# A change to a kernel

A Trainium2 kernel in Tile for eight cores. Each change is traced through the code before it is run; then its result is given, and at the end why.

## The inputs

From the reference program:

~~~python
D_MODEL = 1024
BATCH = 1
SEQ = 512
DEPTH = 2
N_MIXERS = 2
N_SSD = (DEPTH + 1) // 2
N_GMLP = DEPTH // 2
SSD_EXPAND = 2
SSD_INNER = SSD_EXPAND * D_MODEL
SSD_HEADDIM = 64
SSD_HEADS = SSD_INNER // SSD_HEADDIM
SSD_GROUPS = 8
SSD_STATE = 128
SSD_CONV_DIM = SSD_INNER + 2 * SSD_GROUPS * SSD_STATE
SSD_IN_DIM = 2 * SSD_INNER + 2 * SSD_GROUPS * SSD_STATE + SSD_HEADS
CONV_K = 4
CHUNK = 128
DT_MIN = 0.001
DT_MAX = 0.1
GMLP_INNER = 2 * D_MODEL
GMLP_GROUPS = 16
GMLP_GROUP_DIM = GMLP_INNER // GMLP_GROUPS
GMLP_CHUNK = 128
FFN_DIM = int(math.ceil((8 * D_MODEL / 3) / 256) * 256)
PLE_DIM = 256
RMS_EPS = 1e-6
LN_EPS = 1e-5
kernel_name = 'hybrid_ssd_gmlp_trunk'
_first_inputs = setup_float32
_narrow_inputs = setup_float32
~~~

The reference program's inputs, by name, type and shape, before any split over the cores:

~~~text
x: bfloat16 [1, 512, 1024]
p: bfloat16 [2, 1, 512, 256]
norm_mix: bfloat16 [2, 1024]
norm_ffn: bfloat16 [2, 1024]
ssd_w_in: bfloat16 [1, 1024, 6176]
ssd_conv_w: bfloat16 [1, 4, 4096]
ssd_conv_b: bfloat16 [1, 4096]
ssd_dt_bias: bfloat16 [1, 32]
ssd_a_log: bfloat16 [1, 32]
ssd_d: bfloat16 [1, 32]
ssd_norm_w: bfloat16 [1, 2048]
ssd_w_out: bfloat16 [1, 2048, 1024]
gmlp_w_in: bfloat16 [1, 1024, 4096]
gmlp_b_in: bfloat16 [1, 4096]
gmlp_ln_w: bfloat16 [1, 2048]
gmlp_ln_b: bfloat16 [1, 2048]
gmlp_w_s: bfloat16 [1, 16, 128, 128]
gmlp_b_s: bfloat16 [1, 16, 128]
gmlp_w_out: bfloat16 [1, 2048, 1024]
ffn_w_gate: bfloat16 [2, 1024, 2816]
ffn_w_up: bfloat16 [2, 1024, 2816]
ffn_w_down: bfloat16 [2, 2816, 1024]
ple_w_proj: bfloat16 [2, 256, 1024]
ple_norm: bfloat16 [2, 1024]
ple_gate_norm: bfloat16 [2, 1024]
ple_w_gate: bfloat16 [2, 1024, 1024]
final_norm: bfloat16 [1024]
~~~

## The kernel

This version passes the check below. Parts that the changes do not touch are left out, as marked.

~~~python
from concourse import mybir
import concourse.bass as bass
BF = mybir.dt.bfloat16
HF = mybir.dt.float16
F32 = mybir.dt.float32
ALU = mybir.AluOpType
ACT = mybir.ActivationFunctionType
AX = mybir.AxisListType
G = [list(range(8))]
W8 = ("core_a", "core_b", "hbm")
NP = 2
BUFS = {"esq": 1, "ew": 1, "ot": 1, "rws": 1, "sqx": 1, "rwf": 1, "sg": 3}
ROW_TILES = ("esq", "ew", "rws", "rwf", "a2s", "nsq", "nhw", "nrs", "hns")
SSD_TILES = ("sqx", "rh", "dtv", "dtn", "cbm", "wm", "xd", "xe", "bt", "sd", "g", "y1", "gs", "gss", "gn")
HOP = 0.12
class Steps:
    def __init__(self):
        self.free = {"PE": 0.3, "DVE": 0.3, "ACT": 0.3, "POOL": 1.3, "DMA": 1.2}
        self.writes, self.live, self.done = {}, [], {}
        self.end, self.cols, self.ticks, self.log = 0.0, {}, {}, []
    def pe_rate(self, t):
        k = int(t / 3.413)
        if self.cols.get(k - 1, 0) < 3060:
            return 1200.0
        return 2400.0 if self.cols.get(k - 2, 0) < 3060 else 1950.0
    def span(self, ap):
        dims = ap.ap
        width = dims[0][0] or 1
        lo = ap.offset % width if isinstance(ap.offset, int) else 0
        return lo, lo + sum((n - 1) * st for st, n in dims[1:]) + 1
    def ready(self, ap):
        lo, hi = self.span(ap)
        w = self.writes.get(ap.name, {})
        if (lo, hi) in w:
            return w[lo, hi]
        return max((t for (a, b), t in w.items() if a < hi and b > lo), default=0.0)
    def note(self, eng, op, outs, ins, dur=None, after=0.0):
        n = outs[0].free_size()
        dep = max([self.ready(a) for a in ins] + [0.0])
        t = max(self.free[eng], dep + HOP if dep else 0.0, after)
        if eng == "PE":
            n = ins[-1].free_size() if op == "matmul" else n
            if str(ins[0].dtype).endswith("32"):
                n *= 4
            dur = max(n / self.pe_rate(t), 0.026)
            k = int(t / 3.413)
            self.cols[k] = self.cols.get(k, 0) + n
        elif eng == "DVE":
            dur = 0.07 + n * (0.00105 if op in ("tensor_tensor", "scalar_tensor_tensor", "tensor_copy") else 0.0008)
        elif eng == "ACT":
            dur = 0.17 + n * 0.0007
        elif eng == "POOL":
            dur = 0.51 + 0.15 * (n - 1) if outs[0].ap[0][1] <= 128 and n <= 2 else 0.14 + n * 0.0017
        self.free[eng] = t + dur
        self.end = max(self.end, t + dur)
        for o in outs:
            self.writes.setdefault(o.name, {})[self.span(o)] = t + dur
    def move(self, dst, src, nbytes, rate, lat, after=0.0):
        t = max(self.free["DMA"], after)
        if src is not None:
            t = max(t, self.ready(src) + 0.45)
        self.free["DMA"] = t + nbytes / rate
        self.end = max(self.end, self.free["DMA"] + lat)
        self.writes.setdefault(dst.name, {})[self.span(dst)] = self.free["DMA"] + lat
    def add(self, gen, prio):
        self.live.append([gen, prio, self.free["PE"], None])
    def fire(self, name, lat=0.0):
        self.done[name] = self.end + HOP
    def run(self):
        while self.live:
            for th in self.live:
                if th[3] is not None and th[3] in self.done:
                    th[2], th[3] = max(th[2], self.done[th[3]]), None
            free = [th for th in self.live if th[3] is None]
            now = max(self.free["PE"], min(th[2] for th in free))
            th = min((th for th in free if th[2] <= now), key=lambda th: (th[1], th[2]))
            self.end = th[2]
            try:
                r = next(th[0])
            except StopIteration:
                self.live.remove(th)
                continue
            if isinstance(r, str):
                th[3] = r
                continue
            th[2] = self.end + HOP if r[1] else now
            if len(r) > 2:
                th[1] = r[2]
class Engine:
    def __init__(self, steps, real, eng):
        self.steps, self.real, self.eng, self.last = steps, real, eng, None
    def __getattr__(self, op):
        f = getattr(self.real, op)
        def call(*a, **k):
            r = f(*a, **k)
            self.last = r
            if op in ("dma_start", "partition_id", "preload_act_table", "preload_act_table_set", "memset", "affine_select"):
                return r
            aps = [x for x in list(a) + [v for n, v in k.items() if n not in ("out", "accum_out")] if hasattr(x, "free_size")]
            outs = [k[n] for n in ("out", "accum_out") if n in k]
            if "out" not in k:
                outs, aps = [aps[0]] + outs, aps[1:]
            if op == "bn_aggr" or op == "bn_stats":
                self.steps.note(self.eng, op, outs, aps, after=self.steps.free[self.eng])
            else:
                self.steps.note(self.eng, op, outs, aps)
            return r
# ... lines 108 to 124 left out
def kernel(tc, ins, outs):
    nc = tc.nc
    E = Steps()
    V, S, P, T = (Engine(E, r, e) for r, e in ((nc.vector, "DVE"), (nc.scalar, "ACT"), (nc.gpsimd, "POOL"), (nc.tensor, "PE")))
    out = outs[0]
    def dep(later, earlier):
        tc.add_manual_dep(
            later.ins,
            earlier.ins.name,
            mybir.DependencyInfo(mybir.DependencyClass.Sync, mybir.DependencyReason.DATA),
            reason="issue order",
        )
# ... lines 137 to 140 left out
    ):
# ... lines 142 to 144 left out
        tmp0 = tmp_cm.__enter__()
        class wk:
            @staticmethod
            def tile(shape, dt, name):
                return (tmp0 if name in SSD_TILES else common if name in ROW_TILES else late_cm[1]).tile(shape, dt, name=name, bufs=BUFS.get(name, 2))
        early_cm = tc.sbuf_pool(name="early", bufs=1)
        ep = early_cm.__enter__()
        def ct(shape, dt=BF, name=None):
            return pools[-1].tile(shape, dt, name=name)
        def et(shape, dt=BF, name=None):
            return ep.tile(shape, dt, name=name)
        def pt(shape, dt=F32, tag="a", name="pa"):
            return ps.tile(shape, dt, tag=tag, name=name, bufs={"a": 4, "t": 2, "s": 2}[tag])
        xr = et([128, 4, 1024], name="xr")
        xin = ins["x"][0].rearrange("(j p) d -> p j d", p=128)
        r2 = lambda a: a.rearrange("l (k c) -> (l k) c", c=128)
        onesf = ct([128, 128], name="onesf")
        V.memset(onesf[:], 1.0)
        warm = ct([128, 256], name="warm")
        V.memset(warm[:], 0.0)
        ident = ct([128, 128], name="ident")
        P.affine_select(out=ident[:], in_=onesf[:], pattern=[[-1, 128]], compare_op=ALU.is_equal, fill=0.0, base=0, channel_multiplier=1)
        def D(out, in_):
            r = nc.sync.dma_start(out=out, in_=in_)
            n = out.partition_size() * out.free_size() * 2
            run = in_.ap[-1][1] * 2
            E.move(out, None, n, 335e3 if run >= 512 else 180e3, 0.9, E.free["PE"] if E.live else 0.0)
            return r
        vr0 = ct([8, 128], name="vr0")
        vr1 = ct([22, 128], name="vr1")
        vr2 = ct([68, 128], name="vr2")
        hv = ct([128, 3, 4], name="hv")
        D(out=xr[:, 0:2, :], in_=xin[:, 0:2, :])
        S.dma_start(out=vr0[:], in_=r2(ins["norm_mix"][0:1, :]))
        S.dma_start(out=hv[:, 1, :], in_=ins["ssd_a_log"][0:1, :].to_broadcast((128, 4)))
        S.dma_start(out=hv[:, 0, :], in_=ins["ssd_dt_bias"][0:1, :].to_broadcast((128, 4)))
# ... lines 181 to 188 left out
        for m in range(2):
            D(out=vr1[4 * m : 4 * m + 4, :], in_=cw[:, bass.ds(pid * 256 + 128 * m, 128)])
        D(out=xr[:, 2:4, :], in_=xin[:, 2:4, :])
        for m in range(2):
            D(out=vr1[8 + 4 * m : 12 + 4 * m, :], in_=cw[:, bass.ds(pid * 128 + 2048 + 1024 * m, 128)])
        wb = et([128, 8, 128], name="wb")
        D(out=wb[:], in_=w_in[:, bass.ds(pid * 128 + 4096, 128)].rearrange("(k p) c -> p k c", p=128))
        D(out=vr1[16:18, :], in_=r2(ins["ssd_conv_b"][:, bass.ds(pid * 256, 256)]))
        D(out=vr1[18:20, :], in_=ins["ssd_conv_b"].rearrange("l (b c) -> (l b) c", c=1024)[2:4, bass.ds(pid * 128, 128)])
        D(out=vr1[20:22, :], in_=r2(ins["ssd_norm_w"]))
        wc = et([128, 8, 128], name="wc")
        D(out=wc[:], in_=w_in[:, bass.ds(pid * 128 + 5120, 128)].rearrange("(k p) c -> p k c", p=128))
        D(out=hv[:, 2, :], in_=ins["ssd_d"][0:1, :].to_broadcast((128, 4)))
        wz = et([128, 8, 256], name="wz")
        D(out=wz[:], in_=w_in[:, bass.ds(pid * 256, 256)].rearrange("(k p) c -> p k c", p=128))
        wo = et([128, 2, 1024], name="wo")
        D(out=wo[:], in_=ins["ssd_w_out"][0].rearrange("(m p) c -> p m c", p=128))
        xo = et([16, 4, 1024], name="xo")
        D(out=xo[:], in_=ins["x"][0].rearrange("(j c i) d -> i j c d", j=4, c=8)[:, :, bass.ds(pid, 1), :].rearrange("i j c d -> i j (c d)"))
        D(out=vr2[0:8, :], in_=r2(ins["norm_mix"][1:2, :]))
        D(out=vr2[8:24, :], in_=r2(ins["norm_ffn"]))
        D(out=vr2[24:40, :], in_=r2(ins["ple_norm"]))
        D(out=vr2[40:56, :], in_=r2(ins["ple_gate_norm"]))
        D(out=vr2[56:64, :], in_=ins["final_norm"][:].rearrange("(k c) -> k c", c=128))
        D(out=vr2[64:66, :], in_=r2(ins["gmlp_b_in"][:, bass.ds(pid * 256, 256)]))
        D(out=vr2[66:68, :], in_=r2(ins["gmlp_ln_w"]))
        po = et([16, 2, 4, 256], name="po")
        for l in range(2):
            D(out=po[:, l], in_=ins["p"][l, 0].rearrange("(j c i) d -> i j c d", j=4, c=8)[:, :, bass.ds(pid, 1), :].rearrange("i j c d -> i j (c d)"))
        tri = ct([128, 128], name="tri")
        P.affine_select(out=tri[:], in_=onesf[:], pattern=[[1, 128]], compare_op=ALU.is_ge, fill=0.0, base=0, channel_multiplier=-1)
        stri = ct([128, 128], name="stri")
        P.affine_select(out=stri[:], in_=onesf[:], pattern=[[-1, 128]], compare_op=ALU.is_gt, fill=0.0, base=0, channel_multiplier=1)
        mhalf = ct([128, 64], F32, name="mhalf")
        V.memset(mhalf[:], -0.5)
        def rsqrt(dst, src):
            p, n = src.shape
            P.tensor_tensor(dst, src, mhalf[0:p, 0:n], ALU.pow)
        wg, wu, wd, wpg, wpp = [], [], [], [], []
        def load_ffn(l):
            g = ct([128, 8, 352], name=f"wg{l}")
            d1 = nc.sync.dma_start(out=g[:], in_=ins["ffn_w_gate"][l].rearrange("(k p) c -> p k c", p=128))
            u = ct([128, 8, 352], name=f"wu{l}")
            nc.sync.dma_start(out=u[:], in_=ins["ffn_w_up"][l].rearrange("(k p) c -> p k c", p=128))
            d = ct([128, 3, 1024], name=f"wd{l}")
            nc.sync.dma_start(out=d[:, 0:2, :], in_=ins["ffn_w_down"][l][0:256, :].rearrange("(k p) c -> p k c", p=128))
            nc.sync.dma_start(out=d[0:96, 2, :], in_=ins["ffn_w_down"][l][256:352, :])
            wg.append(g), wu.append(u), wd.append(d)
        def load_ple(l):
            pp = ct([128, 2, 1024], name=f"wpp{l}")
            nc.sync.dma_start(out=pp[:], in_=ins["ple_w_proj"][l].rearrange("(k p) c -> p k c", p=128))
            pg = ct([128, 8, 1024], name=f"wpg{l}")
            for q in range(2):
                nc.sync.dma_start(out=pg[:, 4 * q : 4 * q + 4, :], in_=ins["ple_w_gate"][l].rearrange("(k p) c -> p k c", p=128)[:, 4 * q : 4 * q + 4, :])
            wpp.append(pp), wpg.append(pg)
        gw = []
        load_ffn(0)
# ... lines 246 to 256 left out
        for q in range(NP):
            for s in range(4):
                if s < 2:
                    a2a_d[s, q] = ct([128, 8, 256], HF if s == 0 else BF, name=f"a2a{s}_{q}")
                    ag_d[s, q] = ct([128, 8, 8, 32], HF, name=f"ag{s}_{q}")
                    shared += [a2a_d[s, q][:], ag_d[s, q][:]]
                else:
                    a2a_d[s, q], ag_d[s, q] = a2a_d[1, q], ag_d[s - 2, q]
            st_d[q] = ct([128, 8, 12], F32, name=f"st{q}")
            shared.append(st_d[q][:])
            for j in range(2):
                fin_d[q, j] = ag_d[0, q][:].rearrange("p r o t -> p (r o t)").bitcast(BF)[:, 1024 * j : 1024 * j + 1024]
        with tc.collective(replica_groups=G, shared_outs=shared, sems=11 * NP) as cc:
            sems = list(cc.sems)
            def send(dst, src, **kw):
                sem = sems.pop(0)
                n = dst.partition_size() * dst.free_size() * (4 if str(dst.dtype).endswith("32") else 2)
                E.move(dst, src, n, 360e3, 0.45)
                inc = cc.remote_dma_broadcast_einops(dst, src, remote_sem=sem, **kw)
                cc.wait_inc(sem, inc, acquire=[dst])
            pwm = pt([128, 256], F32, "s", "pss")
            for i in range(13):
                T.matmul(pwm[:], onesf[:], warm[:], start=True, stop=True)
            identf = ct([128, 128], F32, name="identf")
            V.tensor_copy(identf[:], ident[:])
            identh = ct([128, 128], HF, name="identh")
            V.tensor_copy(identh[:], ident[:])
            nm0 = ct([128, 8], F32, name="nm0")
            pv = pt([128, 8], BF, "t", "pt")
            T.transpose(pv[:], vr0[:], ident[0:8, 0:8])
            V.tensor_copy(nm0[:], pv[:])
            vec1 = ct([128, 22], F32, name="vec1")
            vec = ct([128, 68], F32, name="vec")
            nmix = [nm0[:], vec[:, 0:8]]
            nffn = [vec[:, 8:16], vec[:, 16:24]]
            nple = [vec[:, 24:32], vec[:, 32:40]]
            nplg = [vec[:, 40:48], vec[:, 48:56]]
            nfin = vec[:, 56:64]
            def vecs(dst, src):
                n = dst.shape[1]
                pv = pt([128, n], BF, "t", "pt")
                T.transpose(pv[:], src[:], ident[0:n, 0:n])
                V.tensor_copy(dst[:], pv[:])
            hnT = et([128, 8, 512], HF, name="hnT")
            pre = et([128, 4, 515], HF, name="pre")
            V.memset(pre[:, :, 0:3], 0.0)
            rsb = et([128, 512], F32, name="rsb")
            ssx = ct([128, 4], F32, name="ssx")
            rsx = ct([128, 4], F32, name="rsx")
            def x_stats(q):
                for j in (2 * q, 2 * q + 1):
                    sqx = wk.tile([128, 1024], BF, name="sqx")
                    S.activation(sqx[:], xr[:, j, :], ACT.Square, accum_out=ssx[:, j : j + 1])
            def x_half(q):
                for k2 in range(4):
                    px = pt([128, 2, 256], BF, "t", "pt")
                    for kk in range(2):
                        k = 2 * k2 + kk
                        for jj in range(2):
                            T.transpose(px[:, kk, 128 * jj : 128 * jj + 128], xr[:, 2 * q + jj, 128 * k : 128 * k + 128], ident[:])
                    for kk in range(2):
                        k = 2 * k2 + kk
                        if kk and q:
                            S.activation(hnT[:, k, 256 * q : 256 * q + 256], px[:, kk, :], ACT.Copy, scale=nmix[0][:, k : k + 1])
                        else:
                            V.tensor_scalar(hnT[:, k, 256 * q : 256 * q + 256], px[:, kk, :], nmix[0][:, k : k + 1], None, ALU.mult)
                    yield 0.4, 0
            def x_rs(q):
                sl = slice(2 * q, 2 * q + 2)
                V.tensor_scalar(rsx[:, sl], ssx[:, sl], 1.0 / 1024, 1e-6, ALU.mult, ALU.add)
                rsqrt(rsx[:, sl], rsx[:, sl])
            def x_rsb(q):
                pb = pt([128, 256], F32, "s", "pss")
                for jj in range(2):
                    T.matmul(pb[:, 128 * jj : 128 * jj + 128], rsx[:, 2 * q + jj : 2 * q + jj + 1].to_broadcast((128, 128)), identf[:], start=True, stop=True)
                S.copy(rsb[:, 256 * q : 256 * q + 256], pb[:])
            dg = et([128, 4, 4, 128], HF, name="dg")
            dD = et([128, 2, 128], HF, name="dD")
            aneg = ct([128, 4], F32, name="aneg")
            def conv_setup():
                for c in range(4):
                    P.tensor_tensor(
                        dg[:, c, :, :],
                        ident[:].unsqueeze(1).to_broadcast((128, 4, 128)),
                        vec1[:, 4 * c : 4 * c + 4].unsqueeze(2).to_broadcast((128, 4, 128)),
                        ALU.mult,
                    )
                for m in range(2):
                    P.tensor_tensor(
                        dD[:, m, :].rearrange("p (h c) -> p h c", c=64),
                        ident[:].rearrange("p (h c) -> p h c", c=64),
                        hv[:, 2, 2 * m : 2 * m + 2].unsqueeze(2).to_broadcast((128, 2, 64)),
                        ALU.mult,
                    )
# ... lines 351 to 355 left out
            def decay():
                pd = pt([128, 4, 4], F32, "s", "pss")
                for j in range(4):
                    for k in range(8):
                        T.matmul(pd[:, j, :], hnT[:, k, 128 * j : 128 * j + 128], wdt[:, k, :], start=k == 0, stop=k == 7)
                yield 0.8, 0
                yield "rs1"
                v = wk.tile([128, 4, 4], F32, name="dtv")
                na = wk.tile([128, 4, 4], F32, name="dtn")
# ... lines 365 to 375 left out
                for j in range(4):
                    for i, mt in enumerate((tri, stri, onesf)):
                        T.matmul(pm[:, j, 4 * i : 4 * i + 4], mt[:], dab[:, j, :], start=True, stop=True)
                S.activation(sm[:], pm[:], ACT.Exp)
                yield 0.3, 0
                for j in range(4):
                    rh = wk.tile([128, 4, 128], BF, name="rh")
                    (P if j % 2 else V).tensor_tensor(
                        rh[:],
                        tri[:].unsqueeze(1).to_broadcast((128, 4, 128)),
                        dab[:, j, :].unsqueeze(2).to_broadcast((128, 4, 128)),
                        ALU.mult,
                    )
                    yield 0, 0.5
                    pl = pt([128, 512], F32, "s", "pss")
                    T.matmul(pl[:], stri[:], rh[:], start=True, stop=True)
                    S.activation(Lm[:, j, :], pl[:], ACT.Exp)
                S.preload_act_table(ACT.Silu)
                E.fire("decay")
                yield 0, 0
            def aneg_setup():
                S.activation(aneg[:], hv[:, 1, :], ACT.Exp)
                V.tensor_scalar(aneg[:], aneg[:], -1.0, None, ALU.mult)
            h = ct([128, 8, 64], F32, name="h")
            pT = ct([128, 4, 64], name="pT")
            def own_rows():
                px = pt([128, 8, 64], BF, "t", "pt")
                for o in range(8):
                    for j in range(4):
                        T.transpose(px[:, o, 16 * j : 16 * j + 16], xo[:, j, 128 * o : 128 * o + 128], ident[0:16, 0:16])
                V.tensor_copy(h[:], px[:])
                px = pt([128, 4, 64], BF, "t", "pt")
                for l in range(2):
                    for k in range(2):
                        for j in range(4):
                            T.transpose(px[:, 2 * l + k, 16 * j : 16 * j + 16], po[:, l, j, 128 * k : 128 * k + 128], ident[0:16, 0:16])
                V.tensor_copy(pT[:], px[:])
            xbc = et([128, 4, 512], HF, name="xbc")
            sz = et([128, 4, 256], F32, name="sz")
            yT = et([128, 2, 512], HF, name="yT")
            st = et([128, 4, 256], name="st")
            waiting = []
            def in_xbc(q, cs):
                t0, N = 256 * q, 256
                for c in cs:
                    w = (wx[:, :, 0:128], wx[:, :, 128:256], wb[:], wc[:])[c]
                    pp = pt([128, N])
                    for k in range(8):
                        T.matmul(pp[:], w[:, k, :], hnT[:, k, t0 : t0 + N], start=k == 0, stop=k == 7)
                    waiting.append((q, c, pp))
                    yield 1.05, 0
            def evac_thread():
                n = 0
                for q in range(2):
# ... lines 430 to 432 left out
                    for c in range(4):
                        while not waiting:
                            yield 0, 0.3
                        q_, c_, pp = waiting.pop(0)
                        assert (q_, c_) == (q, c)
                        V.tensor_tensor(pre[:, c, 3 + 256 * q : 259 + 256 * q], pp[:], rsb[:, 256 * q : 256 * q + 256], ALU.mult)
                        yield 0, 0
                    E.fire(f"pre{q}")
            def rs_thread():
                for q in range(2):
                    x_stats(q)
                    yield 0, 1
                    x_rs(q)
                    yield 0, 1
                    E.fire(f"rs{q}")
            def conv(q):
                t0, N = 256 * q, 256
                for c in range(4):
                    pp = pt([128, N])
                    for t in range(4):
                        T.matmul(pp[:], dg[:, c, t, :], pre[:, c, t0 + t : t0 + t + N], start=t == 0, stop=t == 3)
                    S.activation(xbc[:, c, t0 : t0 + N], pp[:], ACT.Silu, bias=vec1[:, 16 + c : 17 + c])
                    yield 0.53, 0
            def in_z(q):
                for j in (2 * q, 2 * q + 1):
                    pp = pt([128, 256])
                    for k in range(8):
                        T.matmul(pp[:], hnT[:, k, 128 * j : 128 * j + 128], wz[:, k, :], start=k == 0, stop=k == 7)
                    S.activation(sz[:, j, :], pp[:], ACT.Silu, scale=rsx[:, j : j + 1])
                    yield 1.05, 0
            hb = lambda a: a.unsqueeze(2).to_broadcast((128, 4, 64))
            h4 = lambda a: a.rearrange("p (h c) -> p h c", c=64)
            sds = {}
            def ssd_chunk(j):
                cs = slice(128 * j, 128 * j + 128)
                B, C = xbc[:, 2, cs], xbc[:, 3, cs]
                ptk = pt([128, 384], HF, "t", "pt")
                for c in range(3):
                    T.transpose(ptk[:, 128 * c : 128 * c + 128], xbc[:, c, cs], identh[:])
                pcb = pt([128, 128], F32, "s", "pss")
                T.matmul(pcb[:], B, C, start=True, stop=True)
                xd = wk.tile([128, 256], BF, name="xd")
                V.tensor_tensor(h4(xd[:]), h4(ptk[:, 0:256]), hb(dt[:, j, :]), ALU.mult)
                bt = wk.tile([128, 128], BF, name="bt")
                S.copy(bt[:], ptk[:, 256:384])
                cbm = wk.tile([128, 128], BF, name="cbm")
                V.tensor_tensor(cbm[:], pcb[:], tri[:], ALU.mult)
                wm = wk.tile([128, 4, 128], BF, name="wm")
                V.tensor_tensor(wm[:], Lm[:, j, :].rearrange("p (h l) -> p h l", l=128), cbm[:].unsqueeze(1).to_broadcast((128, 4, 128)), ALU.mult)
                yield 0.3, 0.6
                xe = wk.tile([128, 256], BF, name="xe")
# ... lines 484 to 487 left out
                if j < 3:
                    pst = pt([128, 256])
                    T.matmul(pst[:], bt[:], xe[:], start=True, stop=True)
                py = pt([128, 256])
                for m in range(2):
                    T.matmul(py[:, 128 * m : 128 * m + 128], xbc[:, m, cs], dD[:, m, :], start=True, stop=False, skip_group_check=True)
                    for hh in (2 * m, 2 * m + 1):
                        T.matmul(py[:, 64 * hh : 64 * hh + 64], wm[:, hh, :], xd[:, 64 * hh : 64 * hh + 64], start=False, stop=True, skip_group_check=True)
                if j > 0:
                    pyo = pt([128, 256])
                    T.matmul(pyo[:], C, st[:, j, :], start=True, stop=True)
                if j == 0:
                    S.copy(st[:, 1, :], pst[:])
                elif j < 3:
                    V.tensor_tensor(st[:, j + 1, :], sds[j][:], pst[:], ALU.add)
                g = wk.tile([128, 256], F32, name="g")
                if j > 0:
                    y1 = wk.tile([128, 256], F32, name="y1")
                    V.tensor_tensor(h4(y1[:]), h4(pyo[:]), hb(sm[:, j, 0:4]), ALU.mult)
                    V.tensor_tensor(y1[:], y1[:], py[:], ALU.add)
                    V.tensor_tensor(g[:], y1[:], sz[:, j, :], ALU.mult)
                else:
                    V.tensor_tensor(g[:], py[:], sz[:, j, :], ALU.mult)
                yield 0.6, 0.6
                if j < 2:
                    sds[j + 1] = wk.tile([128, 256], F32, name="sd")
                    P.tensor_tensor(h4(sds[j + 1][:]), h4(st[:, j + 1, :]), hb(sm[:, j + 1, 8:12]), ALU.mult)
                E.fire(f"st{j + 1}", 0.3)
                yield 0, 0.6
                gs = wk.tile([128, 256], BF, name="gs")
                ss = wk.tile([128, 1], F32, name="gss")
                S.activation(gs[:], g[:], ACT.Square, accum_out=ss[:])
                yield 0, 0.7
                V.tensor_scalar(ss[:], ss[:], 1.0 / 256, 1e-5, ALU.mult, ALU.add)
                yield 0, 0.25
                rsqrt(ss[:], ss[:])
                yield 0, 0.7
                gn = wk.tile([128, 256], HF, name="gn")
                V.tensor_scalar(gn[:], g[:], ss[:], None, ALU.mult)
                yield 0, 0.35
                pg = pt([128, 2, 128], HF, "t", "pt")
                for m in range(2):
                    T.transpose(pg[:, m, :], gn[:, 128 * m : 128 * m + 128], identh[:])
                for m in range(2):
                    V.tensor_scalar(yT[:, m, cs], pg[:, m, :], vec1[:, 20 + m : 21 + m], None, ALU.mult)
                yield 0.13, 0.6
            def partial_send(s, q, rows, movs):
                src = wk.tile([128, 8, 8, 32], HF if s == 0 else BF, "a2s")
                for o2 in range(4):
                    pp = pt([128, 2, 256])
                    for oo in range(2):
                        o = 2 * o2 + oo
                        for i, (w, mv) in enumerate(zip(rows, movs)):
                            T.matmul(pp[:, oo, :], w[:, 128 * o : 128 * o + 128], mv, start=i == 0, stop=i == len(movs) - 1)
                    dst = src[:, :, 2 * o2 : 2 * o2 + 2, :].rearrange("p s o t -> p o s t")
                    sv = pp[:].rearrange("p o (s t) -> p o s t", t=32)
                    if o2 % 2:
                        S.copy(dst, sv)
                    else:
                        V.tensor_copy(dst, sv)
                    yield 0.265 * len(movs), 0.7 if o2 == 3 else 0
                send(a2a_d[s, q][:], src[:].rearrange("p s o t -> p s (o t)"), rearrange="R p S f -> S p R f")
                yield 0, 3.0, q / 10
            def rows_of(q):
                return h[:, :, 32 * q : 32 * q + 32]
            def reduce_rows(s, q):
                pp = pt([128, 8, 32])
                for r in range(8):
                    T.matmul(pp[:].rearrange("p o t -> p (o t)"), ident[:], a2a_d[s, q][:, r, :], start=r == 0, stop=r == 7)
                hr = rows_of(q)
                V.tensor_tensor(hr, hr, pp[:], ALU.add)
                yield 1.05, 0.6
            def square_rows(q):
                sq = wk.tile([128, 8, 32], BF, name="nsq")
                S.activation(sq[:], rows_of(q), ACT.Square)
                return sq
            def spread(rs, nt):
                pb = pt([128, nt], F32, "s", "pss")
                T.matmul(pb[:], rs[:].to_broadcast((nt, 128)), identf[0:nt, 0:nt], start=True, stop=True)
                return pb
            def norm_rs(q, nt=32, sq=None, up=1.0):
                if sq is None:
                    sq = square_rows(q)
                    yield 0, 0.5
                pn = pt([nt, 1], F32, "s", "pss")
                for o in range(8):
                    T.matmul(pn[:], sq[:, o, :], onesf[:, 0:1], start=o == 0, stop=o == 7)
                rs = wk.tile([nt, 1], F32, name="nrs")
                V.tensor_scalar(rs[:], pn[:], 1.0 / 1024 / up**2, 1e-6 / up**2, ALU.mult, ALU.add)
# ... lines 577 to 580 left out
            def norm_send(s, q, w):
                hr = rows_of(q)
                hw = wk.tile([128, 8, 32], F32, name="nhw")
                P.tensor_tensor(hw[:], hr, w.unsqueeze(2).to_broadcast((128, 8, 32)), ALU.mult)
                rs = yield from norm_rs(q)
                pb = spread(rs, 32)
                hn = wk.tile([128, 8, 32], HF, name="hns")
                V.tensor_tensor(hn[:], hw[:], pb[:].unsqueeze(1).to_broadcast((128, 8, 32)), ALU.mult)
                yield 0.1, 0.5
                send(ag_d[s, q][:].rearrange("p r o t -> p r (o t)"), hn[:].rearrange("p o t -> p (o t)"), repeat="R p f -> S p R f")
                yield 0, 2.7, 2 + s + q / 10
            def ffn(l, s_in, s_out, q):
                d = ag_d[s_in, q]
                mid = wk.tile([128, 3, 256], BF, name="mid")
                for t in range(3):
                    M = 128 if t < 2 else 96
# ... lines 597 to 602 left out
                    sg = wk.tile([128, 256], F32, name="sg")
                    S.activation(sg[:M, :], pgu[:M, 0, :], ACT.Silu)
                    V.tensor_tensor(mid[:M, t, :], sg[:M, :], pgu[:M, 1, :], ALU.mult)
                    yield 1.05, t == 2
                rows = [wd[l][:, 0, :], wd[l][:, 1, :], wd[l][0:96, 2, :]]
                movs = [mid[:, 0, :], mid[:, 1, :], mid[0:96, 2, :]]
                yield from partial_send(s_out, q, rows, movs)
            eh = ct([128, 2, 8, 64], F32, name="eh")
            def ple_embed(l):
                pe = pt([128, 8, 64])
                for o in range(8):
                    for k in range(2):
                        T.matmul(pe[:, o, :], wpp[l][:, k, 128 * o : 128 * o + 128], pT[:, 2 * l + k, :], start=k == 0, stop=k == 1)
                sq = wk.tile([128, 8, 64], BF, name="esq")
                S.activation(sq[:], pe[:], ACT.Square)
                ew = wk.tile([128, 8, 64], F32, name="ew")
                V.scalar_tensor_tensor(ew[:], pe[:], 0.5, nple[l].unsqueeze(2).to_broadcast((128, 8, 64)), ALU.mult, ALU.mult)
                yield 0.55, 1.0
                rs = yield from norm_rs(0, 64, sq)
                pb = spread(rs, 64)
                V.tensor_tensor(eh[:, l, :, :], ew[:], pb[:].unsqueeze(1).to_broadcast((128, 8, 64)), ALU.mult)
                yield 0.1, 0
            def ple(l, q):
                hr = rows_of(q)
                e = eh[:, l, :, 32 * q : 32 * q + 32]
                hg = wk.tile([128, 8, 32], HF, name="hg")
# ... lines 629 to 632 left out
                for o in range(8):
# ... lines 634 to 638 left out
                    if o == 3:
                        next(pn)
                        base = wk.tile([128, 8, 32], F32, name="pbase")
# ... lines 642 to 648 left out
                rb = wk.tile([128, 32], F32, name="prb")
                V.tensor_copy(rb[:], pb[:])
                th = wk.tile([128, 8, 32], F32, name="pth")
# ... lines 652 to 660 left out
            def gmlp_setup():
                pw = pt([128, 2, 128], BF, "t", "pt")
                for g in range(2):
                    T.transpose(pw[:, g, :], wsn[:, g, :], ident[:])
                V.tensor_tensor(wsT[:], pw[:], tri[:].unsqueeze(1).to_broadcast((128, 2, 128)), ALU.mult)
                yield 0.15, 0.8
                prs = pt([128, 2, 128], F32, "s", "pss")
                for g in range(2):
                    T.matmul(prs[0:1, g, :], onesf[:, 0:1], wsT[:, g, :], start=True, stop=True)
                rws = wk.tile([1, 2, 2, 128], BF, name="rws")
                rwf = wk.tile([1, 2, 128], F32, name="rwf")
                V.tensor_copy(rwf[:], prs[0:1, :, :])
                V.tensor_copy(rws[:, 0, :, :], rwf[:])
                V.tensor_tensor(rws[:, 1, :, :], rwf[:], rws[:, 0, :, :], ALU.subtract)
                yield 0.15, 1.2
                pc = pt([128, 2, 128], F32, "s", "pss")
                for g in range(2):
                    gs = slice(128 * g, 128 * g + 128)
                    T.matmul(pc[:, g, :], lnbr[:, gs], rws[:, 0, g, :], start=True, stop=False)
                    T.matmul(pc[:, g, :], lnbr[:, gs], rws[:, 1, g, :], start=False, stop=False)
                    T.matmul(pc[:, g, :], onesf[0:1, :], bsr[:, g, :], start=False, stop=True)
                V.tensor_copy(Cg[:], pc[:])
                yield 0.4, 0
            def gmlp(q):
                d = ag_d[1, q]
                wgi, wgo = gw
                vv = wk.tile([128, 2, 256], F32, name="vv")
                bst = wk.tile([128, 2, 6], F32, name="bst")
                uu = wk.tile([128, 2, 256], BF, name="uu")
                def gather(jj):
                    dc = wk.tile([128, 8, 128], HF, name="dc")
                    V.tensor_copy(dc[:].rearrange("p k (r i) -> p k r i", i=16), d[:, :, :, 16 * jj : 16 * jj + 16].rearrange("p r k i -> p k r i"))
                    return dc
                def v_part(jj, dc):
                    pp = pt([128, 256])
                    for k in range(8):
                        T.matmul(pp[:], dc[:, k, :], wgi[:, k, 256:512], start=k == 0, stop=False)
                    T.matmul(pp[:], onesf[0:1, :], bvv[:], start=False, stop=True)
                    S.activation(vv[:, jj, :], pp[:], ACT.Gelu)
                    V.bn_stats(bst[:, jj, :], vv[:, jj, :])
                def u_part(g):
                    pu = pt([128, 256])
                    for k in range(8):
                        T.matmul(pu[:], wgi[:, k, 128 * g : 128 * g + 128], d[:, :, k, :], start=k == 0, stop=k == 7)
                    S.activation(
                        uu[:, g, :].rearrange("p (j r i) -> p r j i", j=2, i=16),
                        pu[:].rearrange("p (r j i) -> p r j i", j=2, i=16),
                        ACT.Gelu,
                        bias=vec[:, 64 + g : 65 + g],
                    )
                dc = gather(0)
# ... lines 712 to 722 left out
                mv = wk.tile([128, 2, 2], F32, name="mv")
                rs = wk.tile([128, 2], F32, name="lrs")
                vn = wk.tile([128, 2, 256], BF, name="vn")
                agg = wk.tile([128, 2, 8, 6], F32, name="agg")
# ... lines 727 to 736 left out
                gm = wk.tile([128, 2, 256], BF, name="gm")
                for g in range(2):
                    pm = pt([128, 2, 128])
                    for jj in range(2):
                        T.matmul(pm[:, jj, :], vn[:, jj, 128 * g : 128 * g + 128], wsT[:, g, :], start=True, stop=True)
                    m1 = wk.tile([128, 2, 128], F32, name="m1")
                    V.scalar_tensor_tensor(m1[:], pm[:], vec[:, 66 + g : 67 + g], Cg[:, g, :].unsqueeze(1).to_broadcast((128, 2, 128)), ALU.mult, ALU.add)
                    V.tensor_tensor(gm[:, g, :], m1[:].rearrange("p j t -> p (j t)"), uu[:, g, :], ALU.mult)
                yield 0.28, 1.6
                movs = [gm[:, g, :].rearrange("p (j r i) -> p r j i", j=2, i=16) for g in range(2)]
                yield from partial_send(2, q, [wgo[:, g, :] for g in range(2)], movs)
            def final_rows(q):
                hr = rows_of(q)
                hw = wk.tile([128, 8, 32], HF, name="hg")
# ... lines 751 to 756 left out
                for i in range(2):
                    for o in range(4):
                        T.matmul(pf[i][:, 128 * o : 128 * o + 128], hw[:, 4 * i + o, :], identh[:], start=True, stop=True)
                next(pn)
                try:
# ... lines 762 to 765 left out
                ot = wk.tile([32, 1024], BF, name="ot")
                V.tensor_scalar(ot[:, 0:512], pf[0][:], rs[:], None, ALU.mult)
                S.activation(ot[:, 512:1024], pf[1][:], ACT.Copy, scale=rs[:])
                yield 0, 0.8
                for j in range(2):
                    send(fin_d[q, j], ot[16 * j : 16 * j + 16, :], repeat="R p f -> S (R p) f")
                yield 0, 2.0
                for j in range(2):
                    c = 2 * q + j
                    D(out=out[0, 128 * c : 128 * c + 128, :], in_=fin_d[q, j])
            def front():
                yield from x_half(0)
                yield from in_xbc(0, (0,))
                yield from x_half(1)
                E.fire("x1")
                vecs(vec1, vr1)
                conv_setup()
                yield from in_xbc(0, (1, 2, 3))
                yield from in_xbc(1, (0,))
                yield "pre0"
                yield from in_xbc(1, (1, 2, 3))
                yield "decay"
                yield from conv(0)
                E.fire("conv0", 0.4)
                yield from in_z(0)
                yield from conv(1)
                E.fire("conv1", 0.4)
                yield from in_z(1)
                vecs(vec, vr2)
                own_rows()
                yield 1.2, 0
                E.fire("own", 0.4)
            def decay_thread():
                yield "x1"
                aneg_setup()
                yield from decay()
            left = [0, 1]
            def chunk_thread(j):
                yield f"conv{j // 2}"
                yield "decay"
                yield from ssd_chunk(j)
                E.fire(f"y{j}")
            def part(q):
                for j in range(2):
                    yield f"y{2 * q + j}"
                movs = [yT[:, m, 256 * q : 256 * q + 256].rearrange("p (j r i) -> p r j i", j=2, i=16) for m in range(2)]
                yield from partial_send(0, q, [wo[:, m, :] for m in range(2)], movs)
                left.remove(q)
                if not left:
                    switch()
                yield "own"
                yield from reduce_rows(0, q)
                yield from norm_send(0, q, nffn[0])
                yield "late"
                yield from ffn(0, 0, 1, q)
                yield "embed0"
                yield from reduce_rows(1, q)
                yield from ple(0, q)
                yield from norm_send(1, q, nmix[1])
                yield from gmlp(q)
                yield from reduce_rows(2, q)
# ... lines 827 to 831 left out
            def switch():
                early_cm.__exit__(None, None, None)
                tmp_cm.__exit__(None, None, None)
                late_cm.append(tc.sbuf_pool(name="late", bufs=1, reuse_waits="tile"))
                pools.append(late_cm[0].__enter__())
                late_cm.append(pools[-1])
                E.fire("late")
                E.add(load_thread(), -2)
            def load_thread():
# ... lines 841 to 846 left out
                pp = ct([128, 2, 1024], name="wpp1")
                pg = ct([128, 8, 1024], name="wpg1")
                gw.extend((wgi, wgo))
                wg.append(g), wu.append(u), wd.append(d), wpp.append(pp), wpg.append(pg)
                kp = lambda a: a.rearrange("(k p) c -> p k c", p=128)
                gin = ins["gmlp_w_in"][0]
# ... lines 853 to 859 left out
                    for i in range(2):
                        jobs.append((t[:, 4 * i : 4 * i + 4, :], kp(ins[n][1])[:, 4 * i : 4 * i + 4, :]))
                jobs.append((d[:, 0:2, :], kp(ins["ffn_w_down"][1][0:256, :])))
                jobs.append((d[0:96, 2, :], ins["ffn_w_down"][1][256:352, :]))
                for i in range(4):
                    jobs.append((pg[:, 2 * i : 2 * i + 2, :], kp(ins["ple_w_gate"][1])[:, 2 * i : 2 * i + 2, :]))
                for n, (dst, src) in enumerate(jobs):
                    dep(D(out=dst, in_=src), T.last)
                    if n == 3:
                        E.fire("wpp1")
                    yield 0, 2.6
            def embed_thread():
                yield "own"
                yield from ple_embed(0)
                E.fire("embed0")
                yield from gmlp_setup()
                yield "wpp1"
                yield from ple_embed(1)
            E.add(front(), 8)
            E.add(rs_thread(), -2)
            E.add(evac_thread(), -2)
            E.add(decay_thread(), -1)
            for j in range(4):
                E.add(chunk_thread(j), 1 + j / 10)
            for q in range(NP):
                E.add(part(q), 1 + q / 10)
            E.add(embed_thread(), 2.5)
            with tc.manual_schedule(engines={getattr(mybir.EngineType, e) for e in ("PE", "DVE", "Activation", "Pool", "SP")}):
                E.run()
            late_cm[0].__exit__(None, None, None)
~~~

## The check

Each version is built for the chip and then run in the instruction-level simulator with its race detector on. The run must end, and the outputs must be finite and agree with the reference within bounds. A version can fail by a data race, a semaphore race, a deadlock, NaN or inf, wrong values, a read of memory that it has not written, or a refusal by the build. The simulator fills memory that was never written with NaN and refuses most reads of bytes that still belong to an earlier tile. Tile gives a tile its slot at its first write; tiles of one tag take their slots in the order in which the code first writes them, while other ready work may be reordered; a deadlock over slots is found when the kernel is built.

## Change 1, to the kernel above

~~~diff
--- before.py
+++ after.py
@@ -17,9 +17,9 @@
     def __init__(self):
         self.free = {"PE": 0.3, "DVE": 0.3, "ACT": 0.3, "POOL": 1.3, "DMA": 1.2}
         self.writes, self.live, self.done = {}, [], {}
-        self.end, self.cols, self.ticks, self.log = 0.0, {}, {}, []
+        self.end, self.cols, self.filler = 0.0, {}, None
     def pe_rate(self, t):
-        k = int(t / 3.413)
+        k = int((t + 8.6) / 3.4133)
         if self.cols.get(k - 1, 0) < 3060:
             return 1200.0
         return 2400.0 if self.cols.get(k - 2, 0) < 3060 else 1950.0
@@ -43,7 +43,7 @@
             if str(ins[0].dtype).endswith("32"):
                 n *= 4
             dur = max(n / self.pe_rate(t), 0.026)
-            k = int(t / 3.413)
+            k = int((t + 8.6) / 3.4133)
             self.cols[k] = self.cols.get(k, 0) + n
         elif eng == "DVE":
             dur = 0.07 + n * (0.00105 if op in ("tensor_tensor", "scalar_tensor_tensor", "tensor_copy") else 0.0008)
@@ -74,6 +74,9 @@
             free = [th for th in self.live if th[3] is None]
             now = max(self.free["PE"], min(th[2] for th in free))
             th = min((th for th in free if th[2] <= now), key=lambda th: (th[1], th[2]))
+            if self.filler is not None and th[2] < 1e6:
+                while self.free["PE"] < th[2] - 0.35:
+                    self.filler()
             self.end = th[2]
             try:
                 r = next(th[0])
@@ -202,6 +205,7 @@
         wz = et([128, 8, 256], name="wz")
         D(out=wz[:], in_=w_in[:, bass.ds(pid * 256, 256)].rearrange("(k p) c -> p k c", p=128))
         wo = et([128, 2, 1024], name="wo")
+        woh = wo[:].rearrange("p m c -> p (m c)").bitcast(HF).rearrange("p (m c) -> p m c", m=2)
         D(out=wo[:], in_=ins["ssd_w_out"][0].rearrange("(m p) c -> p m c", p=128))
         xo = et([16, 4, 1024], name="xo")
         D(out=xo[:], in_=ins["x"][0].rearrange("(j c i) d -> i j c d", j=4, c=8)[:, :, bass.ds(pid, 1), :].rearrange("i j c d -> i j (c d)"))
@@ -277,6 +281,11 @@
             pwm = pt([128, 256], F32, "s", "pss")
             for i in range(13):
                 T.matmul(pwm[:], onesf[:], warm[:], start=True, stop=True)
+            def start_fillers():
+                pw = pt([128, 256], F32, "t", "pt")
+                def filler():
+                    T.matmul(pw[:], onesf[:], warm[:], start=True, stop=True)
+                E.filler = filler
             identf = ct([128, 128], F32, name="identf")
             V.tensor_copy(identf[:], ident[:])
             identh = ct([128, 128], HF, name="identh")
@@ -316,10 +325,7 @@
                             T.transpose(px[:, kk, 128 * jj : 128 * jj + 128], xr[:, 2 * q + jj, 128 * k : 128 * k + 128], ident[:])
                     for kk in range(2):
                         k = 2 * k2 + kk
-                        if kk and q:
-                            S.activation(hnT[:, k, 256 * q : 256 * q + 256], px[:, kk, :], ACT.Copy, scale=nmix[0][:, k : k + 1])
-                        else:
-                            V.tensor_scalar(hnT[:, k, 256 * q : 256 * q + 256], px[:, kk, :], nmix[0][:, k : k + 1], None, ALU.mult)
+                        V.tensor_scalar(hnT[:, k, 256 * q : 256 * q + 256], px[:, kk, :], nmix[0][:, k : k + 1], None, ALU.mult)
                     yield 0.4, 0
             def x_rs(q):
                 sl = slice(2 * q, 2 * q + 2)
@@ -392,6 +398,8 @@
                     S.activation(Lm[:, j, :], pl[:], ACT.Exp)
                 S.preload_act_table(ACT.Silu)
                 E.fire("decay")
+                for m in range(2):
+                    P.tensor_scalar(woh[:, m, :], wo[:, m, :], vec1[:, 20 + m : 21 + m], None, ALU.mult)
                 yield 0, 0
             def aneg_setup():
                 S.activation(aneg[:], hv[:, 1, :], ACT.Exp)
@@ -445,6 +453,9 @@
                     x_rs(q)
                     yield 0, 1
                     E.fire(f"rs{q}")
+                vecs(vec1, vr1)
+                conv_setup()
+                E.fire("dg")
             def conv(q):
                 t0, N = 256 * q, 256
                 for c in range(4):
@@ -528,8 +539,7 @@
                 pg = pt([128, 2, 128], HF, "t", "pt")
                 for m in range(2):
                     T.transpose(pg[:, m, :], gn[:, 128 * m : 128 * m + 128], identh[:])
-                for m in range(2):
-                    V.tensor_scalar(yT[:, m, cs], pg[:, m, :], vec1[:, 20 + m : 21 + m], None, ALU.mult)
+                S.copy(yT[:, :, cs], pg[:])
                 yield 0.13, 0.6
             def partial_send(s, q, rows, movs):
                 src = wk.tile([128, 8, 8, 32], HF if s == 0 else BF, "a2s")
@@ -778,23 +788,17 @@
                 yield from in_xbc(0, (0,))
                 yield from x_half(1)
                 E.fire("x1")
-                vecs(vec1, vr1)
-                conv_setup()
                 yield from in_xbc(0, (1, 2, 3))
                 yield from in_xbc(1, (0,))
                 yield "pre0"
                 yield from in_xbc(1, (1, 2, 3))
-                yield "decay"
+                yield "dg"
                 yield from conv(0)
                 E.fire("conv0", 0.4)
                 yield from in_z(0)
                 yield from conv(1)
                 E.fire("conv1", 0.4)
                 yield from in_z(1)
-                vecs(vec, vr2)
-                own_rows()
-                yield 1.2, 0
-                E.fire("own", 0.4)
             def decay_thread():
                 yield "x1"
                 aneg_setup()
@@ -809,7 +813,7 @@
                 for j in range(2):
                     yield f"y{2 * q + j}"
                 movs = [yT[:, m, 256 * q : 256 * q + 256].rearrange("p (j r i) -> p r j i", j=2, i=16) for m in range(2)]
-                yield from partial_send(0, q, [wo[:, m, :] for m in range(2)], movs)
+                yield from partial_send(0, q, [woh[:, m, :] for m in range(2)], movs)
                 left.remove(q)
                 if not left:
                     switch()
@@ -869,7 +873,13 @@
                         E.fire("wpp1")
                     yield 0, 2.6
             def embed_thread():
-                yield "own"
+                yield "y1"
+                vecs(vec, vr2)
+                own_rows()
+                yield 1.2, 0
+                E.fire("own", 0.4)
+                yield "y3"
+                start_fillers()
                 yield from ple_embed(0)
                 E.fire("embed0")
                 yield from gmlp_setup()
~~~

### Trace

1. Hunks in diff order.
   - `Steps`: `ticks` and `log` go, `filler` comes; the window index becomes `int((t + 8.6) / 3.4133)`; `run` may emit fillers.
   - `woh`: an fp16 bitcast of the bytes of `wo`.
   - `start_fillers`: a [128,256] F32 PSUM tile, tag "t" (2 slots).
   - `x_half`: every evacuation moves to VectorE.
   - `decay` end: two GpSimd `tensor_scalar` write `woh` from `wo` and `vec1[:, 20:22]`.
   - `rs_thread`: gains `vecs(vec1, vr1)`, `conv_setup()` and `E.fire("dg")`.
   - `ssd_chunk`: one `S.copy` into `yT`, unscaled.
   - `front`: loses setup, `vecs(vec, vr2)`, `own_rows`; its wait "decay" becomes "dg".
   - `part`: uses `woh`.
   - `embed_thread`: waits "y1", does vec and own rows, fires "own", waits "y3", starts fillers.

2. Does the filler loop end? `while self.free["PE"] < th[2] - 0.35: self.filler()`. The memsets of `onesf` and `warm` are not noted, so `ready` gives 0 and t = free["PE"]. Each matmul adds 256/2400 = 0.107, 0.131 at 1950, or 0.213 at 1200. The target is fixed inside the loop, so it ends. `self.end = th[2]` is set afterwards, so the thread's own times are not disturbed.

3. Can the filler tile exhaust tag "t"? `pw` stays live from its first filler to its last and holds one of two slots. The printed "t" tiles emitted after "y3" come down to `pw` in `gmlp_setup`, written by two transposes and read by one V op before its yield. A late `pg` of chunk 2 would also be written and read without a yield. One slot carries these one after another. The tag of `pf` in `final_rows`, and any PSUM tiles in the hidden lines of `ple`, `ffn` and `gmlp`, cannot be seen. The printed use fits.

4. Can fillers collide or disturb an accumulation? They are TensorE writes with start=True to one full-array tile. The Trainium skill's PSUM page states that the zero region is only the bank holding the output, and that matmuls start and complete in program order. 256 F32 is 1 KiB, and the slot is padded to a bank. No other tile shares it and nobody reads it.

5. Is `vec1` written before each reader? After `E.fire("rs1")` the loop in `rs_thread` ends with no yield, so `vecs`, `conv_setup` and "dg" follow in the same `next`. `decay` has `yield "rs1"`, so its tail reads `vec1` after that emission. `front` waits "dg" before `conv(0)`, which reads `dg` and the bias columns 16..19. `dD` is read only by chunks, after conv. The DMAs into `vr1` and `hv` were emitted before any thread. Every reader is covered.

6. The removed "decay" wait in `front`: who relied on it? `chunk_thread` still has its own `yield "decay"`, which covers `dt`, `sm` and `Lm`. The conv Silu may now fall between decay Exps, and the ScalarE skill page says a load is placed before each activation that needs one; the cost is time.

7. Could `conv(1)` read `pre` before the evacuation of half 1 is emitted? `front` has no "pre1" wait. For c = 0, 1, 2, 3 the evac thread has priority -2 against 8, and polls every 0.12. If it waits on rs1 (its hidden lines), rs1 was fired no later than "dg", so whenever `front` may run, evac may too and wins. Its yields of (0, 0) drain all waiting tiles before `conv(0)` opens a fifth "a" tile. The order holds.

8. `sz` before chunks: after `conv(0)` ends, "conv0" fires and `in_z(0)` emits j=0 in the same `next`, so `sz[:,0,:]` precedes chunk 0. j=1 comes at the next front turn, while chunks 0 and 1 stand at `end + HOP` behind V work. The middle trip j=2 follows "conv1" likewise, and j=3 comes one turn later. Dropping the decay wait only lets `front` get ahead.

9. Are the in-place `woh` writes legal and ordered? Input bf16 and output fp16 are 2 bytes each at identical addresses, [128,1024] per m, so each element replaces itself. The scalar is an SBUF F32 [128,1]; GpSimd touches no PSUM. The bytes come from the `wo` DMA, same tile, so the dependency is tracked. `partial_send(0, ...)` needs y0..y3, and every chunk waits "decay"; the `woh` writes are emitted in that same `next`. Both matmul operands are then fp16.

10. Is the algebra kept? Earlier yT = gn·w[channel]; now yT = gn and row 128m+p of wo is multiplied by `vec1[p, 20+m]`. `wo` is rearranged "(m p) c", so the row agrees with `yT[p, m]`. The product is rounded to fp16, finer than bf16 at these magnitudes. `S.copy(yT[:, :, cs], pg[:])` has shapes [128,2,128] on both sides, and ScalarE may read fp16 PSUM.

11. Do `own_rows` reads of `xo` and `po` precede `early_cm.__exit__`? Those are early-pool tiles, and `switch()` runs once both first sends are emitted, which needs y3. The embed thread is free from y1 at priority 2.5. Chunks 2 and 3 then still have stalls such as `yield 0, 0.7`, each putting th[2] at `end + HOP` beyond ACT, V or P work. In those gaps `now` falls to the smallest ready time, and embed beats `front` at 8. `vecs` and `own_rows` are one `next`, so they are emitted well before the second send ends. This rests on the modelled times, with a wide margin.

12. Readers of `h`, `pT`, `vec`: `part` has `yield "own"` before `reduce_rows`; `ple_embed` follows "own" in its thread; later users follow in `part`. Thread waits: "own" needs y1, "embed0" needs y3, "late" needs both sends; chunks need none of these. No cycle.

13. Could a third live `nrs` (2 slots) block now that `ple_embed` runs beside both parts? V would hold the third write until the first `spread` ends. That spread needs an "s" slot, freed by the second `pn` already read, and needs no later V work. It proceeds.

14. Weighing: no fault follows from the printed lines. The riskiest new access is the late read of `xo` and `po`, closed by the y1 wake-up and the stalls of chunks 2 and 3; next is the filler's slot in "t", closed by sequential use in the printed code. The hidden PSUM tags leave some doubt. The forecast is a pass.

Verdict before the run: it passes the check (chance of passing: 77 in 100).

### Result

The version deadlocked.

~~~text
concourse.bass_interp.DeadlockException: Deadlock detected!
Tile g_696 (needed by I-700, InstTensorTensor from kernel.py::98) is waiting for a slot of tag 'g' (without tag= or offset=, a tile's tag is its name) of pool 'tmp0' (bufs=2); all of that tag's slots are held by g_595, g_632.
If the tiles on a line above must be live at the same time, raise bufs= for their tag or give some of them another tag.
Core 0, ins I-706, InstTensorScalarPtr from kernel.py::98 deadlocked waiting for instruction I-700, InstTensorTensor from kernel.py::98 to start in instruction I-706
Core 0, ins I-708, InstTensorScalarPtr from kernel.py::98 deadlocked waiting for instruction I-706, InstTensorScalarPtr from kernel.py::98 to start in instruction I-708
Core 0, ins I-728, InstMatmult from kernel.py::98 deadlocked
~~~

## Trying a fix

The message says that I-700, a VectorE `tensor_tensor`, needs g_696 while g_595 and g_632 hold both slots of `g`. These fit chunks 2, 0 and 1. A `g` is freed only by the VectorE op `V.tensor_scalar(gn[:], g[:], ss[:], None, ALU.mult)`, four yields later. VectorE runs in the emitted order, so I-706 and I-708, behind I-700, never start; one of them is likely chunk 0's `gn`. `yield "dg"` lets `conv(1)` finish early, and the two `woh` products, modelled at 1.88 each on POOL, delay `rsqrt`; chunk 2 thus overtakes chunk 0's normalisation. All chunks may overlap, so each needs its own `g`. The `gss` tile lives as long. Likewise `nrs` now serves two parts beside `ple_embed`. Deeper tags keep the early convolution.

~~~diff
--- before.py
+++ after.py
@@ -10,5 +10,5 @@
 W8 = ("core_a", "core_b", "hbm")
 NP = 2
-BUFS = {"esq": 1, "ew": 1, "ot": 1, "rws": 1, "sqx": 1, "rwf": 1, "sg": 3}
+BUFS = {"esq": 1, "ew": 1, "ot": 1, "rws": 1, "sqx": 1, "rwf": 1, "sg": 3, "g": 4, "gss": 4, "nrs": 3}
 ROW_TILES = ("esq", "ew", "rws", "rwf", "a2s", "nsq", "nhw", "nrs", "hns")
 SSD_TILES = ("sqx", "rh", "dtv", "dtn", "cbm", "wm", "xd", "xe", "bt", "sd", "g", "y1", "gs", "gss", "gn")
~~~

Four chunks now have four `g` and four `gss` tiles, so neither write waits for a later normalisation. The emitted order does not depend on slot counts, and the tiles written before I-700 already found slots. The two more `g` tiles cost 2 KiB per partition and the others a few dozen bytes, which should fit. The main risks are a second slot fault behind this one, above all the filler's long hold of tag "t", and the hidden lines. Chance of passing: 66 in 100.

The patched version passed the check.

The run confirms that the deeper tags clear this deadlock; the patched version was not run on a chip. It cures and gives up only SBUF space. No run tested `"gss": 4` or `"nrs": 3` alone. "four yields later" should be five; `ss` is first written two yields after `g`, so not "as long"; `nrs` "now" is false: `embed_thread` waited "own" before. The `woh` delay is unproven.

## Why change 1 failed

The rule, from the code and the message: under `tc.manual_schedule` VectorE keeps the emitted order, so a VectorE op that frees a slot must be emitted before the VectorE write that needs it. Before the change `front` waited "decay" before `conv(0)`. So `conv(0)`, `in_z(0)` and `conv(1)` came between "decay" and "conv1", and chunks 0 and 1 likely reached `gn` meanwhile. With `yield "dg"` the convolutions no longer wait for "decay", and the message shows a third `g` write emitted while the first two `g` tiles still held both slots.

On a chip. The build stops while the instructions are being ordered, so no program exists and nothing reaches a chip.

The trace in hindsight. No step counted the slots of "g". Step 8 came nearest: "Dropping the decay wait only lets `front` get ahead." It checked that `sz` is written early enough, not what `front` being ahead does to the four chunk threads. Step 6 called the cost only time, though the wait had also spaced the chunks. Step 12's "No cycle" covered thread events but not slots on an in-order engine, and the slot tests of steps 3, 7 and 13 covered the PSUM tags and `nrs` but no SBUF tile of a chunk. Step 13's "now that `ple_embed` runs beside both parts" is false too: before the change `embed_thread` and both parts waited for the same "own". Step 14's "no fault follows from the printed lines" is therefore false: `bufs=BUFS.get(name, 2)`, four `chunk_thread`s and the five yields between the write of `g` and `gn` show that up to four tiles may be live on two slots, with writer and last reader on VectorE.

Step 7's claim that evac always wins is not proved by its argument: polling sets `th[2]` to `end + HOP`, which may lie past `now`, and then `front` can be chosen. The patched version adds no wait there and passed, and the message reports no fault there.

To carry over. When a change removes a wait between cooperative threads whose issue order is kept, count for each tile that lives across yields how many threads can now hold it at once, and compare that with its bufs, above all where the next write and the freeing read share an engine.
